# A change to a kernel

A Trainium2 kernel in Tile. Each change is traced through the code before it is run; then its result is given, and at the end why.

## The inputs

From the reference program:

~~~python
D_MODEL = 1024
BATCH = 1
SEQ = 512
DEPTH = 2
GRID_W = 64
CTX_LEN = 256
N_MIXERS = 4
GROUP_WIDTH = D_MODEL // N_MIXERS
HEAD_DIM = 64
A_HEADS = GROUP_WIDTH // HEAD_DIM
A_KV_HEADS = A_HEADS // 2
WINDOW = 128
BLK = 128
B_HEADS = GROUP_WIDTH // HEAD_DIM
B_QK_DIM = HEAD_DIM // 2
C_HEADS = GROUP_WIDTH // HEAD_DIM
RET_CHUNK = 128
D_HEADS = GROUP_WIDTH // HEAD_DIM
NA_ROWS = 8
NA_COLS = 16
NA_QCB = 16
NA_KCB = 2 * NA_QCB
D_FF = 4 * D_MODEL
ROPE_BASE = 10000.0
EPS = 1e-6
NEG_INF = -1e30
IN_WIDTHS = (A_HEADS * HEAD_DIM, A_KV_HEADS * HEAD_DIM, A_KV_HEADS * HEAD_DIM,
             2 * B_HEADS * B_QK_DIM, 2 * B_HEADS * B_QK_DIM, B_HEADS * HEAD_DIM,
             C_HEADS * HEAD_DIM, C_HEADS * HEAD_DIM, C_HEADS * HEAD_DIM, C_HEADS * HEAD_DIM,
             D_HEADS * HEAD_DIM, D_HEADS * HEAD_DIM, D_HEADS * HEAD_DIM)
IN_WIDTH = sum(IN_WIDTHS)
kernel_name = 'hybrid_parallel_heads_dit_block'
~~~

The reference program's inputs, by name, type and shape:

~~~text
x: float32 [1, 512, 1024]
c: float32 [1, 1024]
ctx: float32 [1, 256, 1024]
c_ctx: float32 [1024]
w_mod: float32 [2, 1024, 6144]
b_mod: float32 [2, 6144]
norm1_g: float32 [2, 1024]
norm2_g: float32 [2, 1024]
w_in: float32 [2, 1024, 3072]
w_out: float32 [2, 1024, 1024]
a_qnorm_g: float32 [2, 64]
a_knorm_g: float32 [2, 64]
a_sink: float32 [2, 4]
b_qnorm_g: float32 [2, 32]
b_knorm_g: float32 [2, 32]
b_lambda_q1: float32 [2, 32]
b_lambda_k1: float32 [2, 32]
b_lambda_q2: float32 [2, 32]
b_lambda_k2: float32 [2, 32]
b_subln_g: float32 [2, 64]
c_decay_fwd: float32 [2, 4]
c_decay_bwd: float32 [2, 4]
c_gn_g: float32 [2, 64]
d_qnorm_g: float32 [2, 64]
d_knorm_g: float32 [2, 64]
d_rpb: float32 [2, 4, 15, 31]
w_mlp1: float32 [2, 1024, 4096]
w_mlp2: float32 [2, 4096, 1024]
~~~

## The kernel

This version passes the check below. Parts that the changes do not touch are left out, as marked.

~~~python
import math
from contextlib import ExitStack
import numpy as np
import concourse.bass as bass
import concourse.tile as tile
from concourse import mybir
from concourse._compat import with_exitstack
F32 = mybir.dt.float32
F32R = mybir.dt.float32r
AF = mybir.ActivationFunctionType
OP = mybir.AluOpType
PSUM = bass.MemoryType.PSUM
D = 1024
NX = 512
NC_ = 256
NT = NX + NC_
DEPTH = 2
DFF = 4096
EPS = 1e-6
NEG = -1e30
KC = 8
SRC_COLS = {'a_q': 0, 'a_k': 256, 'a_v': 384, 'b_q': 512, 'b_k': 768, 'b_v': 1024,
# ... lines 23 to 25 left out
    def add(name, base, cols):
        t.append((name, [SRC_COLS[base] + c for c in cols]))
# ... lines 28 to 37 left out
TILES = in_tiles()
TIDX = {n: i for i, (n, _) in enumerate(TILES)}
COLS = ['n1'] * 8 + ['n2'] * 8 + ['bm'] * 48 + ['aq', 'ak', 'bq', 'bk', 'bs', 'cg', 'dq', 'dk']
CB = {'n1': 0, 'n2': 8, 'bm': 16}
for _i, _n in enumerate(COLS[64:]):
    CB[_n] = 64 + _i
NCOL = len(COLS)
PRE = ['ak', 'av', 'aq0', 'aq1']
LOADS = 'x0 x1 x2 x3 m0 x4 x5 x6 x7 w0 m1 m2 m3 w1 m4 m5 m6 m7'
AHEAD = 12
LAG = 1
TM = 3
LEAD0 = 0.25
LEAD1 = 0.35
MMB = 3
PTB = 2
PSB = 2
POB = 1
ZQ = 5
U3 = 17
MID = 14
WPRI = 15
PB = 7
PTS = 5
WR = 5
WB = 4
BOOST = 0
GRP = 3
CA = 38
CBB = 26
CC = 22
CD = 18
TAILC = 15e3
MODAT = [1, 2, 2, 2, 3, 3]
ORDER = ['a0 b0 b1 c0 c1 d0 d1'] * 2
def weave(units, ins, ats, cost_in, cost_at, tail, lead, boost, extra):
    n = len(units)
    ready = {}
    def fill_stream():
        for i, (x, u) in enumerate(units):
            g = ins[x](u)
            done = 0
            ex = extra(i)
            for c in ex:
                yield i
            try:
                while True:
                    done += next(g)
                    yield i + min(done / cost_in[x], 0.99)
            except StopIteration as e:
                ready[i] = e.value
            yield i + 1.0
        if tail is not None:
            done = 0
            for c in tail:
                done += c
                yield n + done / TAILC
        while True:
            yield 1e9
    fs = fill_stream()
    pos = 0.0
    for i, (x, u) in enumerate(units):
        while i not in ready:
            pos = next(fs)
        done = 0
        g = ats[x](u, *ready[i])
        while True:
            with boost():
                c = next(g, None)
            if c is None:
                break
            done += c
            goal = i + 1 + min(done / cost_at[x], 1.0) + lead
            while pos < goal:
                pos = next(fs)
    if tail is not None:
        for _ in tail:
            pass
@with_exitstack
def body(ctx: ExitStack, tc, A):
    nc = tc.nc
    V, S, G, T, SY = nc.vector, nc.scalar, nc.gpsimd, nc.tensor, nc.sync
    cons = ctx.enter_context(tc.tile_pool(name="cons", bufs=1))
    main = ctx.enter_context(tc.tile_pool(name="main", bufs=1))
    wp = ctx.enter_context(tc.tile_pool(name="wp", bufs=2))
    pp = ctx.enter_context(tc.tile_pool(name="pp", bufs=1, space=PSUM))
    dr = ctx.enter_context(tc.tile_pool(name="dr", bufs=1, space=bass.MemoryType.DRAM))
    cnt = [0]
    def nm(p):
        cnt[0] += 1
        return f"{p}{cnt[0]}"
    def psmm():
        return pp.tile([128, 512], F32, name=nm("mm"), tag="mm", bufs=MMB)
    def pst():
        return pp.tile([128, 512], F32, name=nm("pt"), tag="pt", bufs=PTB)
    def pso():
        return pp.tile([128, 512], F32, name=nm("po"), tag="po", bufs=POB)
    def pss():
        return pp.tile([128, 512], F32, name=nm("ps"), tag="ps", bufs=PSB)
    S.preload_act_table_set("natural_log_exp_and_others")
    ident = cons.tile([128, 128], F32, name="ident")
    SY.dma_start(out=ident, in_=A['ident'])
    gones = {}
    for G, w in ((1, D), (2, 64), (4, 32)):
        t = cons.tile([128, 128], F32, name=f"gones{G}")
        V.memset(t, 0.0)
        r = 128 // G
        for i in range(G):
            V.memset(t[r * i:r * i + r, r * i:r * i + r], 1.0 / w)
        gones[G] = t
    zcol = cons.tile([128, 1], F32, name="zcol")
    V.memset(zcol, 0.0)
    epsc = cons.tile([128, 1], F32, name="epsc")
    V.memset(epsc, EPS)
    colc = cons.tile([128, 2, NCOL], F32, name="colc")
    SY.dma_start(out=colc, in_=A['cols'])
    cc = cons.tile([128, 2, 8], F32, name="cc")
    SY.dma_start(out=cc, in_=A['cc'])
    rowb = cons.tile([128, 2, 12], F32, name="rowb")
    SY.dma_start(out=rowb, in_=A['rowb'][:, :, 0:12])
    ce = cons.tile([128, 2, 8], F32, name="ce")
    S.activation(ce, cc, AF.Exp, scale=-1.0)
    V.tensor_scalar(ce, ce, 1.0, None, op0=OP.add)
    V.reciprocal(ce, ce)
    sil = cons.tile([128, 8, 32], F32, name="sil")
    V.memset(sil, 0.0)
    V.tensor_tensor(sil[:, :, 0:2].rearrange("p k v -> p v k"), ce, cc, op=OP.mult)
    sel4 = cons.tile([128, 2], F32, name="sel4")
    for i in range(4):
        V.tensor_copy(sel4[32 * i:32 * i + 32], ident[32 * i:32 * i + 32, 32 * i:32 * i + 2])
    sel2 = cons.tile([128, 2, 2], F32, name="sel2")
    V.memset(sel2, 0.0)
    for v in range(2):
        V.memset(sel2[:, v, v:v + 1], 1.0)
    sel2r = cons.tile([128, 2, 2], F32R, name="sel2r")
    S.activation(sel2r, sel2, AF.Copy)
    def rstd(ps, sq, e3, n, G):
        for ap, s, l in ps:
            T.matmul(ap, lhsT=gones[G], rhs=sq[:, s:s + l], start=True, stop=True)
        rsqrt(ps, sq, e3, n)
    def rsqrt(ps, sq, e3, n):
        for ap, s, l in ps:
            S.activation(e3[:, s:s + l], ap, AF.Ln, bias=epsc)
        S.activation(e3[:, :n], e3[:, :n], AF.Exp, scale=-0.5)
        S.activation(sq[:, :n], e3[:, :n], AF.Square)
        for ap, s, l in ps:
            V.scalar_tensor_tensor(sq[:, s:s + l], ap, EPS, sq[:, s:s + l], op0=OP.add, op1=OP.mult)
        V.scalar_tensor_tensor(sq[:, :n], sq[:, :n], -3.0, e3[:, :n], op0=OP.add, op1=OP.mult)
    def split(src, hi, lo):
        S.activation(hi, src, AF.Copy)
        V.tensor_tensor(lo, src, hi.bitcast(F32), op=OP.subtract)
    def wload(src, k0=0, k1=8, dst=None):
        res = []
        for a in range(k0, k1, 4):
            n = min(4, k1 - a)
            r = wp.tile([128, 512], F32, name=nm("wr"), tag="wr", bufs=WR)[:, :128 * n]
            SY.dma_start(out=r, in_=src[:, 128 * a:128 * a + 128 * n])
            if dst is not None:
                hi, lo = dst
            else:
                hi = wp.tile([128, 512], F32R, name=nm("wh"), tag="wh", bufs=WB)
                lo = wp.tile([128, 512], F32R, name=nm("wl"), tag="wl", bufs=WB)
            with tc.high_priority(offset=WPRI):
                split(r, hi[:, :128 * n], lo[:, :128 * n])
            res += [(hi[:, 128 * k:128 * k + 128], lo[:, 128 * k:128 * k + 128]) for k in range(n)]
        return res
    xd = None
    def halves(n):
        r = [(0, 512)]
        if n > 512:
            r.append((512, n - 512))
        return r
    def drain(g):
        try:
            while True:
                next(g)
        except StopIteration as e:
            return e.value
    def gemm(w, act, parts):
        outs = [(psmm()[:, :l], s, l) for s, l in parts]
        for p, s, l in outs:
            for k, ((wh, wl), (ah, al)) in enumerate(zip(w, act)):
                T.matmul(p, lhsT=wh, rhs=ah[:, s:s + l], start=(k == 0), stop=False)
                T.matmul(p, lhsT=wh, rhs=al[:, s:s + l], start=False, stop=False)
                T.matmul(p, lhsT=wl, rhs=ah[:, s:s + l], start=False, stop=(k == len(act) - 1))
                if k % 2 == 1:
                    yield 6 * l * 0.43
        return outs
    def u3(p):
        return main.tile([128, 768], F32, name=nm(p), tag="u3", bufs=U3)
    def u3r(p):
        return main.tile([128, 768], F32R, name=nm(p), tag="u3", bufs=U3)
    def zq():
        return main.tile([128, 768], F32, name=nm("zq"), tag="zq", bufs=ZQ)
    def zm():
        return main.tile([128, 768], F32, name=nm("zm"), tag="zm", bufs=2)
    def mod_add(L, modc, p2, cs, n):
        V.tensor_tensor(modc[:, cs, :], p2[:, 0:2 * n].rearrange("p (j v) -> p j v", v=2),
                        colc[:, L, 16:64][:, cs].unsqueeze(2).to_broadcast([128, n, 2]), op=OP.add)
    def mod_mm(p, k, w):
        j = 32 * (k % 4)
        T.matmul(p[j:j + 32], lhsT=sil[:, k, :], rhs=w, start=(k < 4), stop=(k >= 4))
    def mod_cols(L, modc, p, p2, cs, n):
        row = zm()[:, 0:128 * n]
        S.activation(row, p, AF.Copy)
        for j in range(n):
            T.matmul(p2[:, 2 * j:2 * j + 2], lhsT=row[:, 128 * j:128 * j + 128], rhs=sel4, start=True, stop=True)
        mod_add(L, modc, p2, cs, n)
    def mods_first_load(pool, nb):
        res = []
        for a, l in ((0, 768), (768, 768), (1536, 512)):
            r = u3("w0") if nb % 2 else pool.tile([128, 768], F32, name=nm("w0"), tag="P", bufs=PB)
            SY.dma_start(out=r[:, :l], in_=A['wmod0'][nb, :, a:a + l])
            res += [r[:, c:c + 256] for c in range(0, l, 256)]
        return res
    def mods_first(modc, nb, w):
        p = pst()
        for k in range(8):
            mod_mm(p[:, 0:256], k, w[k])
        mod_cols(0, modc, p[:, 0:256], p[:, 256:260], slice(nb, nb + 9, 8), 2)
    def mods_pe(L, modc, blocks):
        for nb in blocks:
            p = psmm()
            for k in range(8):
                r = wp.tile([128, 512], F32, name=nm("wr"), tag="wr", bufs=WR)
                SY.dma_start(out=r, in_=A['wmod'][L, nb, k // 2][:, 512 * (k % 2):512 * (k % 2) + 512])
                mod_mm(p, k, r)
                yield 215
            mod_cols(L, modc, p, pst(), slice(4 * nb, 4 * nb + 4), 4)
            yield 200
    def mods_dve(L, modc, blocks, pool):
        for nb in blocks:
            acc = pool.tile([128, 2, 512], F32, name=nm("acc"), tag="acc", bufs=1)
            for kk in range(4):
                for j in range(2):
                    r = pool.tile([128, 512], F32, name=nm("wm"), tag="wm", bufs=2)
                    SY.dma_start(out=r, in_=A['wmod'][L, nb, kk, :, 512 * j:512 * j + 512])
                    k = 2 * kk + j
                    for v in range(2):
                        if k == 0:
                            V.tensor_scalar(acc[:, v], r, sil[:, k, v:v + 1], None, op0=OP.mult)
                        else:
                            V.scalar_tensor_tensor(acc[:, v], r, sil[:, k, v:v + 1], acc[:, v], op0=OP.mult, op1=OP.add)
                if kk < 3:
                    yield 0
            p = pst()
            for v in range(2):
                parts = [main.tile([128, 768], F32R, name=nm("az"), tag="zq", bufs=ZQ)[:, 0:512] for _ in range(2)]
                split(acc[:, v], *parts)
                for i, a in enumerate(parts):
                    T.matmul(p[0:2, :], lhsT=sel2r[:, v, :], rhs=a, start=(v == i == 0), stop=(v == i == 1))
            row = zm()[0:2, 0:512]
            S.activation(row, p[0:2, :], AF.Copy)
            p2 = pst()
            for j in range(4):
                T.transpose(p2[:, 2 * j:2 * j + 2], row[:, 128 * j:128 * j + 128], ident[0:2, 0:2])
            mod_add(L, modc, p2, slice(4 * nb, 4 * nb + 4), 4)
            yield 0
    def sqacc(acc, x, s, l, first):
        c = slice(s, s + l)
        if first:
            S.activation(acc[:, c], x[:, c], AF.Square)
        else:
            sq = zq()
            S.activation(sq[:, :l], x[:, c], AF.Square)
            V.tensor_tensor(acc[:, c], acc[:, c], sq[:, :l], op=OP.add)
    def nacc():
        return u3("nacc")
    def gains(gs, modc, base, gcol, k, n):
        V.tensor_scalar(gs[:, k:k + n], modc[:, base + 8 + k:base + 8 + k + n, :], 1.0, -0.5, op0=OP.add, op1=OP.mult)
        V.tensor_tensor(gs[:, k:k + n], gs[:, k:k + n], gcol[:, k:k + n].unsqueeze(2).to_broadcast([128, n, 2]), op=OP.mult)
    def norm_stat(acc, s, l):
        y = zm()
        rstd([(pss()[:, :l], 0, l)], acc[:, s:s + l], y, l, 1)
        return acc[:, s:s + l]
    def norm_chunk(h, k, x, y, gs, modc, base, s, l, v):
        c = slice(s, s + l)
        sh = modc[:, base + k, v:v + 1]
        u = zq()
        V.scalar_tensor_tensor(u[:, :l], x[:, c], gs[:, k, v:v + 1], y, op0=OP.mult, op1=OP.mult)
        S.activation(h[k][0][:, c], u[:, :l], AF.Identity, bias=sh)
        V.scalar_tensor_tensor(h[k][1][:, c], u[:, :l], sh, h[k][0][:, c].bitcast(F32), op0=OP.add, op1=OP.subtract)
    def norm_group(h, xts, y, gs, modc, base, s, l, v):
        for k in range(KC):
            norm_chunk(h, k, xts[k], y, gs, modc, base, s, l, v)
            yield
    def htile(p):
        return main.tile([128, 770], F32R, name=nm(p), tag="h", bufs=16)
    def htiles():
        return [(htile("hh"), htile("hl")) for _ in range(KC)]
    def gstile():
        return cons.tile([128, 8, 2], F32, name=nm("gs"), tag="gs", bufs=2)
    def mods_mlp(pool):
        yield from mods_dve(0, modcs[0], (10, 11), pool)
        yield from mods_dve(1, modcs[1], range(12), pool)
    LATCTX = [(0, 512, 0), (512, 256, 1)]
    modcs = [cons.tile([128, 48, 2], F32, name=f"modc{L}") for L in range(DEPTH)]
    for L in range(DEPTH):
        last = L == DEPTH - 1
        nq = NX if last else NT
# ... lines 338 to 340 left out
        modc = modcs[L]
        att = ExitStack()
        ap_ = att.enter_context(tc.tile_pool(name=f"att{L}", bufs=1))
        if L == 0:
            xts = [None] * 8
            xsrc = A['xT']
            w0, pw, pre = {}, {}, {}
            ms = [pss()[:, :l] for _, l, _ in LATCTX]
            def load(what, i):
                if what == 'x':
                    xts[i] = u3("x")
                    SY.dma_start(out=xts[i], in_=A['xT'][:, i, :])
                    sq = zq()
                    S.activation(sq, xts[i], AF.Square)
                    for p, (s, l, _) in zip(ms, LATCTX):
                        T.matmul(p, lhsT=gones[1], rhs=sq[:, s:s + l], start=(i == 0), stop=(i == 7))
                elif what == 'm':
                    w0[i] = mods_first_load(ap_, i)
                else:
                    for j, n in enumerate(PRE):
                        dst = None
                        if i == 1 and j % 2 == 0:
                            t = ap_.tile([128, 1024], F32R, name=nm("wg"), tag="grp", bufs=GRP)
                            dst = t[:, 0:512], t[:, 512:1024]
                        elif i == 1:
                            dst = [ap_.tile([128, 512], F32R, name=nm("wg"), tag="PT", bufs=PTS) for _ in range(2)]
                        pw[n] = pw.get(n, []) + wload(A['win'][0, TIDX[n]], 4 * i, 4 * i + 4, dst)
            def pre_gemm(k, names):
                ah, al = h[k]
                for n in names:
                    wh, wl = pw[n][k]
                    for p, s, l in pre[n]:
                        T.matmul(p, lhsT=wh, rhs=ah[:, s:s + l], start=(k == 0 and s == 0), stop=False)
                        T.matmul(p, lhsT=wh, rhs=al[:, s:s + l], start=False, stop=False)
                        T.matmul(p, lhsT=wl, rhs=ah[:, s:s + l], start=False, stop=(k == 7 and (s == 0 or n in PRE[1::2])))
            order = [(c[0], int(c[1])) for c in LOADS.split()]
            for c in order[:AHEAD]:
                load(*c)
# ... lines 379 to 381 left out
            y = nacc()
            rsqrt([(p, s, l) for p, (s, l, _) in zip(ms, LATCTX)], y, zm(), NT)
            z, zr = zm(), main.tile([128, 768], F32R, name=nm("zr"), tag="zm", bufs=2)
            V.memset(z[:, 0:512], 0.0)
            S.activation(zr[:, 0:512], z[:, 0:512], AF.Copy)
            for i, n in enumerate(PRE):
                if i % 2 == 0:
# ... lines 389 to 408 left out
        def col(n):
            return cl[:, CB[n]:CB[n] + 1]
        gsc = cons.tile([128, 8], F32, name=nm("gsc"), tag="gsc", bufs=2)
        GI = {}
# ... lines 413 to 418 left out
        SY.dma_start(out=lv[:, 0:128], in_=A['rowb'][:, L, 12:140])
        ls = cons.tile([128, 3], F32, name=nm("ls"), tag="ls", bufs=2)
# ... lines 421 to 425 left out
        nlam = cons.tile([128, 1], F32, name=nm("nlam"), tag="nlam", bufs=2)
        V.tensor_scalar(nlam, ls[:, 2:3], -1.0, None, op0=OP.mult)
        lg = cons.tile([128, 8], F32, name=nm("lg"), tag="lg", bufs=2)
        lsg_emit(nc, cons, nm, rb[:, 4:12], lg)
        nlg = cons.tile([128, 8], F32, name=nm("nlg"), tag="nlg", bufs=2)
        V.tensor_scalar(nlg, lg, -1.0, None, op0=OP.mult)
        of = [None] * 8
        def oft(c):
            of[c] = u3("of")
            return of[c]
        def inproj(name, n):
            if name in pre:
                return pre.pop(name)
            return (yield from gemm(wload(A['win'][L, TIDX[name]]), h, halves(n)))
        def perm(ap):
            return ap[:, 0:512].rearrange("p (b r c) -> p r b c", b=4, r=8, c=16)
        def nat(ap):
            return ap.rearrange("p (r b c) -> p r b c", b=4, r=8, c=16)
        HALF = (slice(0, 64), slice(64, 128))
        def qstack(t, n):
            st = (u3r("qs"), u3r("qs"))
            for h, x in enumerate(st):
                a, b = HALF[h], HALF[1 - h]
                S.activation(x[a, :n], t[a, :n], AF.Copy)
                V.tensor_tensor(x[b, :n], t[a, :n], x[a, :n].bitcast(F32), op=OP.subtract)
            return st
        def kstack(t, n):
            st, lo = (u3r("ks"), u3r("ks")), u3r("kl")
            for h, x in enumerate(st):
                a, b = HALF[h], HALF[1 - h]
                S.activation(x[a, :n], t[a, :n], AF.Copy)
                SY.dma_start(out=x[b, :n].bitcast(F32), in_=x[a, :n].bitcast(F32))
                V.tensor_tensor(lo[a, :n], t[a, :n], x[a, :n].bitcast(F32), op=OP.subtract)
            return st, lo
        def parts(t, n):
            hi, lo = u3r("qh"), u3r("ql")
            split(t[:, :n], hi[:, :n], lo[:, :n])
            return hi, lo
        def ropetab(kind):
            t = ap_.tile([128, 2, 512], F32, name=nm("rt"), tag="grp", bufs=GRP)
            SY.dma_start(out=t, in_=A['rope' + kind])
            return t
        def qk(out, name, n, G, tab=None, gc=None, mask=None, permute=False):
            ps = yield from inproj(name, n)
            sq, t = zq(), zq()
            for p, s, l in ps:
                if permute and s == 0:
                    S.activation(perm(sq), nat(p), AF.Square)
                else:
                    S.activation(sq[:, s:s + l], p, AF.Square)
            for p, s, l in ps:
                if tab is not None and s == 0:
                    S.activation(t[:, 0:512], p, AF.Copy, scale=gc)
                    sh = zq()
                    V.stream_shuffle(sh[:, 0:512], t[:, 0:512], mask)
                    V.tensor_tensor(t[:, 0:512], t[:, 0:512], tab[:, 0], op=OP.mult)
                    V.tensor_tensor(sh[:, 0:512], sh[:, 0:512], tab[:, 1], op=OP.mult)
                    V.tensor_tensor(t[:, 0:512], t[:, 0:512], sh[:, 0:512], op=OP.add)
                elif permute and s == 0:
                    S.activation(perm(t), nat(p), AF.Copy, scale=gc)
                else:
                    S.activation(t[:, s:s + l], p, AF.Copy, scale=gc)
            yield 0
            rstd(ps, sq, zq(), n, G)
            yield n * 1.7
            V.tensor_tensor(t[:, :n], t[:, :n], sq[:, :n], op=OP.mult)
            r = out(t, n)
            yield 0
            return r
        def vt(name, permute=False):
            ps = yield from inproj(name, NT)
            raw = zq()
            for p, s, l in ps:
                if permute and s == 0:
                    S.activation(perm(raw), nat(p), AF.Copy)
                else:
                    S.activation(raw[:, s:s + l], p, AF.Copy)
            vv = ap_.tile([128, 2, 6, 128], F32R, name=nm("vv"), tag="v", bufs=2)
            for s, l in halves(NT):
                p = pst()
                j0, nj = s // 128, l // 128
                for j in range(nj):
                    T.transpose(p[:, 128 * j:128 * j + 128], raw[:, s + 128 * j:s + 128 * j + 128], ident)
                pv = p[:, :l].rearrange("p (j h c) -> p h j c", h=2, c=64)
                split(pv, vv[:, :, j0:j0 + nj, 0:64], vv[:, :, j0:j0 + nj, 64:128])
                yield l
            return vv
        def qkmm(o, q, k, h, qs, ks, keys_first):
            (kd, kl), a = k, HALF[h]
            for i, (x, y) in enumerate(((q[h][:, qs], kd[h][:, ks]), (q[h][a, qs], kl[a, ks]))):
                if keys_first:
                    x, y = y, x
                T.matmul(o, lhsT=x, rhs=y, start=(i == 0), stop=(i == 1))
        def pvmm(po, c0, l, vv, hh, t, ph, pl, start, stop):
            if stop:
                T.matmul(po[0:64, c0:c0 + l], lhsT=vv[:, hh, t, 0:64], rhs=pl, start=False, stop=False)
            T.matmul(po[:, c0:c0 + l], lhsT=vv[:, hh, t], rhs=ph, start=start, stop=stop)
            if not stop:
                T.matmul(po[0:64, c0:c0 + l], lhsT=vv[:, hh, t, 0:64], rhs=pl, start=False, stop=False)
        def evac_t(po, l):
            ev = ap_.tile([64, 512], F32, name=nm("ev"), tag="PT", bufs=PTS)
            S.activation(ev[:, :l], po[64:128, :l], AF.Copy)
            return ev
        def ptile():
            return ap_.tile([128, 768], F32, name=nm("P"), tag="P", bufs=PB)
        def smalls():
            return cons.tile([128, 16], F32, name=nm("sm"), tag="sm", bufs=8)
        def ptt():
            return (ap_.tile([128, 512], F32R, name=nm("pth"), tag="PT", bufs=PTS),
                    ap_.tile([128, 512], F32R, name=nm("ptl"), tag="PT", bufs=PTS))
        def rowmax(dst, src, init, acc):
            V.tensor_tensor_reduce(dst, src, zcol.to_broadcast([128, src.shape[-1]]), 1.0, init, OP.add, OP.max, acc)
        def band_pair(items, sinks):
# ... lines 539 to 545 left out
            for i, (n, q, k, h, mask) in enumerate(items):
                win = [] if n >= 4 else [t for t in (n - 1, n, n + 1) if 0 <= t < 4]
                w = 128 * len(win)
                P = ptile()
# ... lines 550 to 571 left out
        nblk = 4 if last else 6
# ... lines 573 to 575 left out
        def grptile():
            return ap_.tile([128, 1024], F32, name=nm("gp"), tag="grp", bufs=GRP)
        def in_a(_):
            tab = ropetab('A')
            k = yield from qk(kstack, 'ak', NT, 2, tab, GI['ak'], m16)
            v = yield from vt('av')
            q = []
            for r in range(2):
                q.append((yield from qk(qstack, f'aq{r}', nq, 2, tab, GI['aq'], m16)))
            return q, k, v
# ... lines 586 to 617 left out
        def headnorm(raw, n):
            sq = zm()
            S.activation(sq[:, :n], raw[:, :n], AF.Square)
            rstd([(pss()[:, :l], s, l) for s, l in halves(n)], sq, zm(), n, 2)
            return sq
        def in_b(u):
            if u == 0:
                tabs['b'] = ropetab('B')
            tab = tabs['b']
            k = yield from qk(parts, f'bk{u}', NT, 4, tab, GI['bk'], m8)
            v = yield from vt(f'bv{u}')
            q = yield from qk(parts, f'bq{u}', nq, 4, tab, GI['bq'], m8)
            return q, k, v
        def at_b(u, q, k, v):
            vv = v
            raw = oft(2 + u)
            for hh in range(2):
                st = []
# ... lines 636 to 644 left out
                for n2 in range(nblk // 2):
# ... lines 646 to 648 left out
                    for n in (2 * n2, 2 * n2 + 1):
# ... lines 650 to 655 left out
                        for j in range(2):
                            P = ptile()
# ... lines 658 to 665 left out
                        for j in range(2):
                            S.activation(Pj[j][:, :nk], Pj[j][:, :nk], AF.Exp, bias=sm[:, 6 + j:7 + j], accum_out=sm[:, 4 + j:5 + j])
                        V.reciprocal(sm[:, 8:10], sm[:, 4:6])
                        V.tensor_scalar(sm[:, 10:11], sm[:, 9:10], nlam, None, op0=OP.mult)
                        S.activation(Pj[0][:, :nk], Pj[0][:, :nk], AF.Copy, scale=sm[:, 8:9])
                        V.scalar_tensor_tensor(Pj[0][:, :nk], Pj[1][:, :nk], sm[:, 10:11], Pj[0][:, :nk], op0=OP.mult, op1=OP.add)
                        Ps.append(Pj[0])
                        yield 330
                    po = pso()
# ... lines 675 to 688 left out
                    ev = evac_t(po, 256)
                    V.tensor_tensor(raw[rows, 256 * n2:256 * n2 + 256], po[0:64, 0:256], ev[:, 0:256], op=OP.add)
            sq = headnorm(raw, nq)
            V.scalar_tensor_tensor(raw[:, :nq], raw[:, :nq], GI['bs'], sq[:, :nq], op0=OP.mult, op1=OP.mult)
        def cqk(out, name, n, sc):
            ps = yield from inproj(name, n)
            t = zq()
            for p, s, l in ps:
                S.activation(t[:, s:s + l], p, AF.Copy, scale=sc)
            return out(t, n)
        def ctables(hd):
            lf, nlb = lg[:, hd:hd + 1], nlg[:, 4 + hd:5 + hd]
            tb = grptile()
            tx = ap_.tile([128, 2, 512], F32, name=nm("tx"), tag="grp", bufs=GRP)
# ... lines 703 to 737 left out
        def at_c(u, q, k, v, gt, nxt):
            vv = v
            raw = oft(4 + u)
            for hh in range(2):
# ... lines 742 to 746 left out
                for part in range(1 if last else 2):
# ... lines 748 to 751 left out
                    for i, t in enumerate(kts):
# ... lines 753 to 760 left out
                        P = ptile()
# ... lines 762 to 766 left out
                    ev = evac_t(po, l)
                    V.tensor_tensor(raw[rows, qs], po[0:64, :l], ev[:, :l], op=OP.add)
            V.tensor_tensor(gt[:, :nq], gt[:, :nq], raw[:, :nq], op=OP.mult)
            sq = headnorm(raw, nq)
            V.tensor_tensor(raw[:, :nq], gt[:, :nq], sq[:, :nq], op=OP.mult)
        def in_d(u):
            k = yield from qk(kstack, f'dk{u}', NT, 2, None, GI['dk'], None, True)
            v = yield from vt(f'dv{u}', True)
            q = yield from qk(qstack, f'dq{u}', nq, 2, None, GI['dq'], None, True)
            return q, k, v
# ... lines 777 to 826 left out
        xnew = [None] * 8
        def out_ac():
            osp = []
            for c in range(6):
                hi, lo = htile("oh"), htile("ol")
                split(of[c][:, :nq], hi[:, :nq], lo[:, :nq])
                osp.append((hi, lo))
            for m in range(8):
                xr = u3("xr")
                SY.dma_start(out=xr[:, :nq], in_=xsrc[:, m, :nq])
                ps = yield from gemm(wload(A['wout'][L, m], 0, 6), osp, halves(nq))
                xnew[m] = u3("x")
                for p, s, l in ps:
                    V.scalar_tensor_tensor(xnew[m][:, s:s + l], p, modc[:, 16 + m, s // 512:s // 512 + 1], xr[:, s:s + l],
                                           op0=OP.mult, op1=OP.add)
                yield 0
        units = [(x[0], int(x[1])) for x in ORDER[L].split()]
        ins = {'a': in_a, 'b': in_b, 'c': in_c, 'd': in_d}
        ats = {'a': at_a, 'b': at_b, 'c': at_c, 'd': at_d}
        per = (7800 if not last else 5200)
        cost_in = {'a': 4.2 * per, 'b': 3.2 * per, 'c': 4.1 * per, 'd': 3.2 * per}
        cost_at = {x: c * (.82 if last else 1) for x, c in {'a': CA * 1e3, 'b': CBB * 1e3, 'c': CC * 1e3, 'd': CD * 1e3}.items()}
        weave(units, ins, ats, cost_in, cost_at, out_ac(), [LEAD0, LEAD1][L], lambda: tc.high_priority(offset=BOOST),
              lambda i: mods_pe(0, modc, [4 + j for j in range(6) if MODAT[j] == i]) if L == 0 else ())
        att.close()
        mlp = ExitStack()
        mp = mlp.enter_context(tc.tile_pool(name=f"mlp{L}", bufs=1))
        def midt(p):
            return mp.tile([128, 768], F32R, name=nm(p), tag="mid", bufs=MID)
# ... lines 856 to 860 left out
        xts = xnew
# ... lines 862 to 865 left out
        ms = [pss()[:, :l] for _, l, _ in parts]
        for m in range(8):
            ps = drain(gemm(wload(A['wout'][L, m], 6, 8), osp, halves(nq)))
            hi, lo = htile("hh"), htile("hl")
            h2.append((hi, lo))
            sq = zq()
            for (p, _, _), mp_, (s, l, v) in zip(ps, ms, parts):
# ... lines 873 to 875 left out
                V.scalar_tensor_tensor(lo[:, s:s + l], xx, gs2[:, m, v:v + 1], hi[:, s:s + l].bitcast(F32), op0=OP.mult, op1=OP.subtract)
                S.activation(sq[:, s:s + l], xx, AF.Square)
                T.matmul(mp_, lhsT=gones[1], rhs=sq[:, s:s + l], start=(m == 0), stop=(m == 7))
            split(modc[:, 24 + m, :], hi[:, nq:nq + 2], lo[:, nq:nq + 2])
        y2 = nacc()
        rsqrt([(p, s, l) for p, (s, l, _) in zip(ms, parts)], y2, zm(), nq)
        if not last:
            xd = dr.tile([128, 8, 768], F32, name="xd")
        md = mods_mlp(mp) if L == 0 else iter(())
        pend = iter(())
        for Q in range(4):
            mid = []
            for f in range(8):
# ... lines 889 to 891 left out
                b1 = cons.tile([128, 2], F32, name=nm("b1"), tag="b1", bufs=4)
# ... lines 893 to 935 left out
def lsg_emit(nc, pool, nm, src, dst):
    V, S = nc.vector, nc.scalar
    n = src.shape[-1]
    def t(p):
        return pool.tile([128, n], F32, name=nm(p), tag="lsg", bufs=8)
    e, s, q, r = t("le"), t("ls"), t("lq"), t("lr")
    V.tensor_scalar(s, src, -1.0, None, op0=OP.mult)
    V.tensor_tensor(s, s, src, op=OP.min)
    S.activation(e, s, AF.Exp)
    V.tensor_scalar(s, e, 2.0, None, op0=OP.add)
    V.reciprocal(s, s)
    V.tensor_tensor(s, s, e, op=OP.mult)
    V.tensor_tensor(q, s, s, op=OP.mult)
# ... lines 949 to 951 left out
        V.tensor_tensor(r, r, q, op=OP.mult)
        V.tensor_scalar(r, r, 2.0 / (2 * i + 1), None, op0=OP.add)
    V.tensor_tensor(r, r, s, op=OP.mult)
    V.tensor_scalar(s, src, 0.0, None, op0=OP.min)
    V.tensor_tensor(dst, s, r, op=OP.subtract)
def _consts():
# ... lines 958 to 961 left out
    def rope(dh, reps):
# ... lines 963 to 973 left out
        return np.ascontiguousarray(np.stack([np.tile(cos, (reps, 1)), np.tile(sin, (reps, 1))], 1))
# ... lines 975 to 986 left out
def _dbias_index():
    bad = 15 * 31
    qr, qc = np.arange(128) // 16, np.arange(128) % 16
    def blk(n, t):
        kr, kc = np.arange(128) // 16, np.arange(128) % 16 + 16 * t
        qcol = qc + 16 * n
        cs = np.clip(qcol - 8, 0, 48)
        dr = kr[None, :] - qr[:, None] + 7
        dc = np.clip(kc[None, :] - qcol[:, None] + 15, 0, 30)
        ok = (kc[None, :] >= cs[:, None]) & (kc[None, :] < cs[:, None] + 16)
        return np.where(ok, dr * 31 + dc, bad)
    return np.concatenate([blk(0, 0), blk(0, 1), blk(1, 0), blk(1, 1), blk(1, 2), blk(3, 2), blk(3, 3)], 1)
def _pack(inp):
# ... lines 1000 to 1016 left out
    w1 = g['w_mlp1'].reshape(DEPTH, 8, 128, 32, 128).transpose(0, 3, 2, 1, 4)
    a['w1'] = np.ascontiguousarray(w1).reshape(DEPTH, 32, 128, 1024)
    w2 = g['w_mlp2'].reshape(DEPTH, 4, 8, 128, 8, 128).transpose(0, 1, 4, 3, 2, 5)
    a['w2'] = np.ascontiguousarray(w2).reshape(DEPTH, 4, 8, 128, 1024)
    wm = g['w_mod'].reshape(DEPTH, 4, 2, 128, 12, 512).transpose(0, 4, 1, 3, 2, 5)
    a['wmod'] = np.ascontiguousarray(wm).reshape(DEPTH, 12, 4, 128, 1024)
    w0 = g['w_mod'][0, :, :2048].reshape(8, 128, 8, 256).transpose(2, 1, 0, 3)
    w0 = w0.reshape(2, 4, 128, 8, 2, 128).transpose(1, 4, 2, 3, 0, 5)
    a['wmod0'] = np.ascontiguousarray(w0).reshape(8, 128, 2048)
    cols = np.zeros((128, DEPTH, NCOL), f)
    for l in range(DEPTH):
# ... lines 1028 to 1030 left out
        for n, src, d in (('aq', 'a_qnorm_g', 64), ('ak', 'a_knorm_g', 64), ('bq', 'b_qnorm_g', 32), ('bk', 'b_knorm_g', 32)):
            v = g[src][l]
            cols[:, l, CB[n]] = np.tile(v, 128 // d)
        for n, src in (('bs', 'b_subln_g'), ('cg', 'c_gn_g'), ('dq', 'd_qnorm_g'), ('dk', 'd_knorm_g')):
            cols[:, l, CB[n]] = np.tile(g[src][l], 2)
# ... lines 1036 to 1044 left out
def kernel(**inputs):
# ... lines 1046 to 1048 left out
    arrays, A = {}, {}
    for n, a in _pack(inputs).items():
        a = np.ascontiguousarray(a)
        arrays[f"in_{n}_dram"] = a
        A[n] = nc.dram_tensor(f"in_{n}_dram", a.shape, mybir.dt.from_np(a.dtype), kind="ExternalInput").ap()
    A['out'] = nc.dram_tensor("out_0_dram", (128, 8, NX), F32, kind="ExternalOutput").ap()
# ... lines 1055 to 1060 left out
~~~

## The check

Each version is built for the chip and then run in the instruction-level simulator with its race detector on. The run must end, and the outputs must be finite and agree with the reference within bounds. A version can fail by a data race, a semaphore race, a deadlock, NaN or inf, wrong values, a read of memory that it has not written, or a refusal by the build. The simulator fills memory that was never written with NaN and refuses most reads of bytes that still belong to an earlier tile. Tile gives a tile its slot at its first write; tiles of one tag take their slots in the order in which the code first writes them, while other ready work may be reordered; a deadlock over slots is found when the kernel is built. The race detector takes semaphore waits and drains, with what follows from them, as order. Queue order serves between TensorE's matmuls and transposes, except in the row-tile case below; on another engine it does not order a compute instruction's write after an earlier compute instruction's read, whatever the distance. It also counts as data races, when nothing orders them, two engines on one PSUM bank and 32-partition quadrant, reads included; two matmuls from different row tiles of one tiling mode into one bank and quadrant; and two Pool instructions in which different Q7 cores both read or both write the same 16 partitions, the cores being counted from each operand's start partition. A wait on an engine's compute instruction covers its earlier compute instructions. Most reads of SBUF or PSUM bytes last written under another tensor's name are refused, padding included.

## Change 1, to the kernel above

~~~diff
--- before.py
+++ after.py
@@ -42,13 +42,14 @@
 for _i, _n in enumerate(COLS[64:]):
     CB[_n] = 64 + _i
 NCOL = len(COLS)
-PRE = ['ak', 'av', 'aq0', 'aq1']
-LOADS = 'x0 x1 x2 x3 m0 x4 x5 x6 x7 w0 m1 m2 m3 w1 m4 m5 m6 m7'
+PRE = ['ak', 'av']
+LOADS = 'x0 x1 x2 x3 x4 x5 x6 x7 m0 w0 m1 m2 m3 w1 m4 m5 m6 m7'
 AHEAD = 12
 LAG = 1
-TM = 3
-LEAD0 = 0.25
-LEAD1 = 0.35
+TM = 1
+RT = 'pt'
+LEAD0 = 0.35
+LEAD1 = 0.5
 MMB = 3
 PTB = 2
 PSB = 2
@@ -56,30 +57,31 @@
 ZQ = 5
 U3 = 17
 MID = 14
-WPRI = 15
+WPRI = 30
 PB = 7
 PTS = 5
 WR = 5
 WB = 4
 BOOST = 0
 GRP = 3
-CA = 38
-CBB = 26
-CC = 22
-CD = 18
-TAILC = 15e3
-MODAT = [1, 2, 2, 2, 3, 3]
+CA0 = 38
+CB0 = 24
+CC0 = 18
+CD0 = 16
+CA1 = 34
+CB1 = 20
+CC1 = 18
+CD1 = 11
+TAILC = 1e4
+MP = 8
 ORDER = ['a0 b0 b1 c0 c1 d0 d1'] * 2
-def weave(units, ins, ats, cost_in, cost_at, tail, lead, boost, extra):
+def weave(units, ins, ats, cost_in, cost_at, tail, lead, boost):
     n = len(units)
     ready = {}
     def fill_stream():
         for i, (x, u) in enumerate(units):
             g = ins[x](u)
             done = 0
-            ex = extra(i)
-            for c in ex:
-                yield i
             try:
                 while True:
                     done += next(g)
@@ -137,14 +139,23 @@
     S.preload_act_table_set("natural_log_exp_and_others")
     ident = cons.tile([128, 128], F32, name="ident")
     SY.dma_start(out=ident, in_=A['ident'])
-    gones = {}
-    for G, w in ((1, D), (2, 64), (4, 32)):
-        t = cons.tile([128, 128], F32, name=f"gones{G}")
+    gones = cons.tile([128, 128], F32, name="gones")
+    V.memset(gones, 1.0 / D)
+    gmean = {}
+    for w in (64, 32):
+        t = cons.tile([128, 32], F32, name=f"gmean{w}")
         V.memset(t, 0.0)
-        r = 128 // G
-        for i in range(G):
-            V.memset(t[r * i:r * i + r, r * i:r * i + r], 1.0 / w)
-        gones[G] = t
+        for g in range(128 // w):
+            V.memset(t[w * g:w * g + w, w // 32 * g:w // 32 * g + w // 32], 1.0 / w)
+        gmean[w] = t
+    spread = cons.tile([128, 3, 128], F32R, name="spread")
+    with tc.tile_pool(name="sp0", bufs=1) as sp0:
+        t = sp0.tile([128, 3, 128], F32, name="spread0")
+        V.memset(t, 0.0)
+        for j in range(3):
+            V.tensor_copy(t[32 * j:32 * j + 32, j].rearrange("p (g c) -> p g c", c=32),
+                          ident[32 * j:32 * j + 32, 32 * j:32 * j + 4].unsqueeze(2).to_broadcast([32, 4, 32]))
+        S.activation(spread, t, AF.Copy)
     zcol = cons.tile([128, 1], F32, name="zcol")
     V.memset(zcol, 0.0)
     epsc = cons.tile([128, 1], F32, name="epsc")
@@ -159,9 +170,10 @@
     S.activation(ce, cc, AF.Exp, scale=-1.0)
     V.tensor_scalar(ce, ce, 1.0, None, op0=OP.add)
     V.reciprocal(ce, ce)
-    sil = cons.tile([128, 8, 32], F32, name="sil")
-    V.memset(sil, 0.0)
-    V.tensor_tensor(sil[:, :, 0:2].rearrange("p k v -> p v k"), ce, cc, op=OP.mult)
+    silp = cons.tile([128, 48], F32, name="silp")
+    V.memset(silp, 0.0)
+    sil = silp[:, 0:16].rearrange("p (k v) -> p k v", v=2)
+    V.tensor_tensor(sil.rearrange("p k v -> p v k"), ce, cc, op=OP.mult)
     sel4 = cons.tile([128, 2], F32, name="sel4")
     for i in range(4):
         V.tensor_copy(sel4[32 * i:32 * i + 32], ident[32 * i:32 * i + 32, 32 * i:32 * i + 2])
@@ -171,17 +183,30 @@
         V.memset(sel2[:, v, v:v + 1], 1.0)
     sel2r = cons.tile([128, 2, 2], F32R, name="sel2r")
     S.activation(sel2r, sel2, AF.Copy)
-    def rstd(ps, sq, e3, n, G):
+    def rstd(ps, sq, n, w, rr, add=None):
+        nb = n // 256
+        pm = ps[-1][0][0:32 * nb, 0:256]
+        for j in range(nb):
+            pj = pm[32 * j:32 * j + 32]
+            T.matmul(pj, lhsT=gmean[w], rhs=sq[:, 256 * j:256 * j + 256], start=True, stop=add is None)
+            for i in range(0 if add is None else 2):
+                T.matmul(pj[:, 128 * i:128 * i + 128], lhsT=add[:, 8 * j + 4 * i:8 * j + 4 * i + 32], rhs=ident, start=False, stop=(i == 1))
+        q, e3 = sq[0:32 * nb, 0:256], sq[0:32 * nb, 256:512]
+        rsqrt([(pm, 0, 256)], q, e3, 256, add is None)
+        rr = rr[0:32 * nb]
+        split(q, rr[:, 0:256], rr[:, 256:512])
+        for j in range(nb):
+            p, s, _ = ps[j // 2]
+            c = 256 * j - s
+            for i in range(2):
+                T.matmul(p[:, c:c + 256], lhsT=spread[0:32 * nb, j], rhs=rr[:, 256 * i:256 * i + 256], start=(i == 0), stop=(i == 1))
+    def rsqrt(ps, sq, e3, n, eps=True):
         for ap, s, l in ps:
-            T.matmul(ap, lhsT=gones[G], rhs=sq[:, s:s + l], start=True, stop=True)
-        rsqrt(ps, sq, e3, n)
-    def rsqrt(ps, sq, e3, n):
-        for ap, s, l in ps:
-            S.activation(e3[:, s:s + l], ap, AF.Ln, bias=epsc)
+            S.activation(e3[:, s:s + l], ap, AF.Ln, bias=(epsc if eps else zcol)[0:ap.shape[0]])
         S.activation(e3[:, :n], e3[:, :n], AF.Exp, scale=-0.5)
         S.activation(sq[:, :n], e3[:, :n], AF.Square)
         for ap, s, l in ps:
-            V.scalar_tensor_tensor(sq[:, s:s + l], ap, EPS, sq[:, s:s + l], op0=OP.add, op1=OP.mult)
+            V.scalar_tensor_tensor(sq[:, s:s + l], ap, EPS if eps else 0.0, sq[:, s:s + l], op0=OP.add, op1=OP.mult)
         V.scalar_tensor_tensor(sq[:, :n], sq[:, :n], -3.0, e3[:, :n], op0=OP.add, op1=OP.mult)
     def split(src, hi, lo):
         S.activation(hi, src, AF.Copy)
@@ -236,7 +261,7 @@
                         colc[:, L, 16:64][:, cs].unsqueeze(2).to_broadcast([128, n, 2]), op=OP.add)
     def mod_mm(p, k, w):
         j = 32 * (k % 4)
-        T.matmul(p[j:j + 32], lhsT=sil[:, k, :], rhs=w, start=(k < 4), stop=(k >= 4))
+        T.matmul(p[j:j + 32], lhsT=silp[:, 2 * k:2 * k + 32], rhs=w, start=(k < 4), stop=(k >= 4))
     def mod_cols(L, modc, p, p2, cs, n):
         row = zm()[:, 0:128 * n]
         S.activation(row, p, AF.Copy)
@@ -255,16 +280,19 @@
         for k in range(8):
             mod_mm(p[:, 0:256], k, w[k])
         mod_cols(0, modc, p[:, 0:256], p[:, 256:260], slice(nb, nb + 9, 8), 2)
-    def mods_pe(L, modc, blocks):
-        for nb in blocks:
+    def mods_pe(modc):
+        for hb in range(12):
+            r = []
+            for kk in range(4):
+                r.append(wp.tile([128, 512], F32, name=nm("wr"), tag="wr", bufs=WR))
+                SY.dma_start(out=r[kk], in_=A['wmodh'][hb, kk])
             p = psmm()
             for k in range(8):
-                r = wp.tile([128, 512], F32, name=nm("wr"), tag="wr", bufs=WR)
-                SY.dma_start(out=r, in_=A['wmod'][L, nb, k // 2][:, 512 * (k % 2):512 * (k % 2) + 512])
-                mod_mm(p, k, r)
-                yield 215
-            mod_cols(L, modc, p, pst(), slice(4 * nb, 4 * nb + 4), 4)
-            yield 200
+                mod_mm(p[:, 0:256], k, r[k // 2][:, 256 * (k % 2):256 * (k % 2) + 256])
+            mod_cols(0, modc, p[:, 0:256], p[:, 256:260], slice(16 + 2 * hb, 18 + 2 * hb), 2)
+            yield
+        while True:
+            yield
     def mods_dve(L, modc, blocks, pool):
         for nb in blocks:
             acc = pool.tile([128, 2, 512], F32, name=nm("acc"), tag="acc", bufs=1)
@@ -308,7 +336,9 @@
         V.tensor_tensor(gs[:, k:k + n], gs[:, k:k + n], gcol[:, k:k + n].unsqueeze(2).to_broadcast([128, n, 2]), op=OP.mult)
     def norm_stat(acc, s, l):
         y = zm()
-        rstd([(pss()[:, :l], 0, l)], acc[:, s:s + l], y, l, 1)
+        p = pss()[:, :l]
+        T.matmul(p, lhsT=gones, rhs=acc[:, s:s + l], start=True, stop=True)
+        rsqrt([(p, 0, l)], acc[:, s:s + l], y, l)
         return acc[:, s:s + l]
     def norm_chunk(h, k, x, y, gs, modc, base, s, l, v):
         c = slice(s, s + l)
@@ -345,15 +375,12 @@
             xts = [None] * 8
             xsrc = A['xT']
             w0, pw, pre = {}, {}, {}
-            ms = [pss()[:, :l] for _, l, _ in LATCTX]
+            acc1 = nacc()
             def load(what, i):
                 if what == 'x':
                     xts[i] = u3("x")
                     SY.dma_start(out=xts[i], in_=A['xT'][:, i, :])
-                    sq = zq()
-                    S.activation(sq, xts[i], AF.Square)
-                    for p, (s, l, _) in zip(ms, LATCTX):
-                        T.matmul(p, lhsT=gones[1], rhs=sq[:, s:s + l], start=(i == 0), stop=(i == 7))
+                    sqacc(acc1, xts[i], 0, NT, i == 0)
                 elif what == 'm':
                     w0[i] = mods_first_load(ap_, i)
                 else:
@@ -372,15 +399,16 @@
                     for p, s, l in pre[n]:
                         T.matmul(p, lhsT=wh, rhs=ah[:, s:s + l], start=(k == 0 and s == 0), stop=False)
                         T.matmul(p, lhsT=wh, rhs=al[:, s:s + l], start=False, stop=False)
-                        T.matmul(p, lhsT=wl, rhs=ah[:, s:s + l], start=False, stop=(k == 7 and (s == 0 or n in PRE[1::2])))
+                        T.matmul(p, lhsT=wl, rhs=ah[:, s:s + l], start=False, stop=(k == 7 and (s == 0 or n in PRE[1::2] + PRE[-1:])))
             order = [(c[0], int(c[1])) for c in LOADS.split()]
             for c in order[:AHEAD]:
                 load(*c)
             order = order[AHEAD:]
             h = htiles()
             gs = gstile()
-            y = nacc()
-            rsqrt([(p, s, l) for p, (s, l, _) in zip(ms, LATCTX)], y, zm(), NT)
+            y = acc1
+            for s, l, _ in LATCTX:
+                norm_stat(acc1, s, l)
             z, zr = zm(), main.tile([128, 768], F32R, name=nm("zr"), tag="zm", bufs=2)
             V.memset(z[:, 0:512], 0.0)
             S.activation(zr[:, 0:512], z[:, 0:512], AF.Copy)
@@ -430,10 +458,13 @@
         nlg = cons.tile([128, 8], F32, name=nm("nlg"), tag="nlg", bufs=2)
         V.tensor_scalar(nlg, lg, -1.0, None, op0=OP.mult)
         of = [None] * 8
+        modp = mods_pe(modc)
         def oft(c):
             of[c] = u3("of")
             return of[c]
         def inproj(name, n):
+            for _ in range(L == 0 and MP <= TIDX[name] < MP + 12):
+                next(modp)
             if name in pre:
                 return pre.pop(name)
             return (yield from gemm(wload(A['win'][L, TIDX[name]]), h, halves(n)))
@@ -486,9 +517,12 @@
                 else:
                     S.activation(t[:, s:s + l], p, AF.Copy, scale=gc)
             yield 0
-            rstd(ps, sq, zq(), n, G)
-            yield n * 1.7
-            V.tensor_tensor(t[:, :n], t[:, :n], sq[:, :n], op=OP.mult)
+            if RT != 'mm':
+                ps = [((pst() if RT == 'pt' else pss())[:, :l], s, l) for s, l in halves(n)]
+            rstd(ps, sq, n, 128 // G, main.tile([128, 768], F32R, name=nm("rr"), tag="zq", bufs=ZQ))
+            yield n * 1.3
+            for p, s, l in ps:
+                V.tensor_tensor(t[:, s:s + l], t[:, s:s + l], p, op=OP.mult)
             r = out(t, n)
             yield 0
             return r
@@ -615,11 +649,12 @@
                         c = 256 * g + 128 * r
                         V.tensor_tensor(o[r][64 * g:64 * g + 64, 128 * n:128 * n + 128], po[0:64, c:c + 128],
                                         ev[:, c:c + 128], op=OP.add)
-        def headnorm(raw, n):
+        def headnorm(raw, n, add=None):
             sq = zm()
             S.activation(sq[:, :n], raw[:, :n], AF.Square)
-            rstd([(pss()[:, :l], s, l) for s, l in halves(n)], sq, zm(), n, 2)
-            return sq
+            ps = [(pss()[:, :l], s, l) for s, l in halves(n)]
+            rstd(ps, sq, n, 64, main.tile([128, 768], F32R, name=nm("rr"), tag="zm", bufs=2), add)
+            return ps
         def in_b(u):
             if u == 0:
                 tabs['b'] = ropetab('B')
@@ -631,6 +666,7 @@
         def at_b(u, q, k, v):
             vv = v
             raw = oft(2 + u)
+            l0 = cons.tile([128, 6, 2], F32, name=nm("l0"), tag="l0", bufs=2)
             for hh in range(2):
                 st = []
                 for j in range(2):
@@ -664,10 +700,10 @@
                         V.tensor_scalar(sm[:, 6:8], sm[:, 2:4] if lo_k == 0 else sm[:, 0:2], -1.0, None, op0=OP.mult)
                         yield 330
                         for j in range(2):
-                            S.activation(Pj[j][:, :nk], Pj[j][:, :nk], AF.Exp, bias=sm[:, 6 + j:7 + j], accum_out=sm[:, 4 + j:5 + j])
-                        V.reciprocal(sm[:, 8:10], sm[:, 4:6])
-                        V.tensor_scalar(sm[:, 10:11], sm[:, 9:10], nlam, None, op0=OP.mult)
-                        S.activation(Pj[0][:, :nk], Pj[0][:, :nk], AF.Copy, scale=sm[:, 8:9])
+                            S.activation(Pj[j][:, :nk], Pj[j][:, :nk], AF.Exp, bias=sm[:, 6 + j:7 + j],
+                                         accum_out=sm[:, 4:5] if j else l0[:, n, hh:hh + 1])
+                        V.reciprocal(sm[:, 9:10], sm[:, 4:5])
+                        V.tensor_scalar(sm[:, 10:11], sm[:, 9:10], nlam, l0[:, n, hh:hh + 1], op0=OP.mult, op1=OP.mult)
                         V.scalar_tensor_tensor(Pj[0][:, :nk], Pj[1][:, :nk], sm[:, 10:11], Pj[0][:, :nk], op0=OP.mult, op1=OP.add)
                         Ps.append(Pj[0])
                         yield 330
@@ -688,8 +724,12 @@
                         yield 1080
                     ev = evac_t(po, 256)
                     V.tensor_tensor(raw[rows, 256 * n2:256 * n2 + 256], po[0:64, 0:256], ev[:, 0:256], op=OP.add)
-            sq = headnorm(raw, nq)
-            V.scalar_tensor_tensor(raw[:, :nq], raw[:, :nq], GI['bs'], sq[:, :nq], op0=OP.mult, op1=OP.mult)
+            lsq = cons.tile([128, 56], F32, name=nm("lsq"), tag="lsq", bufs=1)
+            V.memset(lsq, 0.0)
+            S.activation(lsq[:, 0:4 * nblk].rearrange("p (n h c) -> p n h c", h=2, c=2),
+                         l0[:, 0:nblk].unsqueeze(3).to_broadcast([128, nblk, 2, 2]), AF.Square, scale=EPS ** 0.5)
+            for p, s, l in headnorm(raw, nq, lsq):
+                V.scalar_tensor_tensor(raw[:, s:s + l], raw[:, s:s + l], GI['bs'], p, op0=OP.mult, op1=OP.mult)
         def cqk(out, name, n, sc):
             ps = yield from inproj(name, n)
             t = zq()
@@ -767,8 +807,8 @@
                     ev = evac_t(po, l)
                     V.tensor_tensor(raw[rows, qs], po[0:64, :l], ev[:, :l], op=OP.add)
             V.tensor_tensor(gt[:, :nq], gt[:, :nq], raw[:, :nq], op=OP.mult)
-            sq = headnorm(raw, nq)
-            V.tensor_tensor(raw[:, :nq], gt[:, :nq], sq[:, :nq], op=OP.mult)
+            for p, s, l in headnorm(raw, nq):
+                V.tensor_tensor(raw[:, s:s + l], gt[:, s:s + l], p, op=OP.mult)
         def in_d(u):
             k = yield from qk(kstack, f'dk{u}', NT, 2, None, GI['dk'], None, True)
             v = yield from vt(f'dv{u}', True)
@@ -845,9 +885,8 @@
         ats = {'a': at_a, 'b': at_b, 'c': at_c, 'd': at_d}
         per = (7800 if not last else 5200)
         cost_in = {'a': 4.2 * per, 'b': 3.2 * per, 'c': 4.1 * per, 'd': 3.2 * per}
-        cost_at = {x: c * (.82 if last else 1) for x, c in {'a': CA * 1e3, 'b': CBB * 1e3, 'c': CC * 1e3, 'd': CD * 1e3}.items()}
-        weave(units, ins, ats, cost_in, cost_at, out_ac(), [LEAD0, LEAD1][L], lambda: tc.high_priority(offset=BOOST),
-              lambda i: mods_pe(0, modc, [4 + j for j in range(6) if MODAT[j] == i]) if L == 0 else ())
+        cost_at = {x: c * 1e3 for x, c in zip('abcd', [[CA0, CB0, CC0, CD0], [CA1, CB1, CC1, CD1]][L])}
+        weave(units, ins, ats, cost_in, cost_at, out_ac(), [LEAD0, LEAD1][L], lambda: tc.high_priority(offset=BOOST))
         att.close()
         mlp = ExitStack()
         mp = mlp.enter_context(tc.tile_pool(name=f"mlp{L}", bufs=1))
@@ -875,7 +914,7 @@
                 S.activation(hi[:, s:s + l], xx, AF.Copy, scale=gs2[:, m, v:v + 1])
                 V.scalar_tensor_tensor(lo[:, s:s + l], xx, gs2[:, m, v:v + 1], hi[:, s:s + l].bitcast(F32), op0=OP.mult, op1=OP.subtract)
                 S.activation(sq[:, s:s + l], xx, AF.Square)
-                T.matmul(mp_, lhsT=gones[1], rhs=sq[:, s:s + l], start=(m == 0), stop=(m == 7))
+                T.matmul(mp_, lhsT=gones, rhs=sq[:, s:s + l], start=(m == 0), stop=(m == 7))
             split(modc[:, 24 + m, :], hi[:, nq:nq + 2], lo[:, nq:nq + 2])
         y2 = nacc()
         rsqrt([(p, s, l) for p, (s, l, _) in zip(ms, parts)], y2, zm(), nq)
@@ -1020,6 +1059,8 @@
     a['w2'] = np.ascontiguousarray(w2).reshape(DEPTH, 4, 8, 128, 1024)
     wm = g['w_mod'].reshape(DEPTH, 4, 2, 128, 12, 512).transpose(0, 4, 1, 3, 2, 5)
     a['wmod'] = np.ascontiguousarray(wm).reshape(DEPTH, 12, 4, 128, 1024)
+    wh = g['w_mod'][0, :, 2048:5120].reshape(4, 2, 128, 12, 256).transpose(3, 0, 2, 1, 4)
+    a['wmodh'] = np.ascontiguousarray(wh).reshape(12, 4, 128, 512)
     w0 = g['w_mod'][0, :, :2048].reshape(8, 128, 8, 256).transpose(2, 1, 0, 3)
     w0 = w0.reshape(2, 4, 128, 8, 2, 128).transpose(1, 4, 2, 3, 0, 5)
     a['wmod0'] = np.ascontiguousarray(w0).reshape(8, 128, 2048)
~~~

### Trace

1. The diff in order.
 - Constants: `PRE` is cut to two names, `LOADS` is reordered, `TM=1`, `RT='pt'`, `WPRI=30`, `MP=8`; `weave` loses `extra`.
 - Constants in SBUF: `gones` becomes one [128,128] tile. New are `gmean[64]` and `gmean[32]` [128,32], `spread` [128,3,128] F32R through the short pool `sp0`, and `silp` [128,48] with `sil` a view of it.
 - `rstd` puts group means into `32*nb` PSUM partitions x 256, takes the root there and spreads it back by matmul; `rsqrt` gains `eps`.
 - `mods_pe` works on 12 half blocks from the new DRAM array `wmodh`, advanced from `inproj`.
 - The first norm uses `sqacc(acc1...)` and `norm_stat`.
 - `qk` takes tag `pt` for the spread result, and `rr` sits in `zq`.
 - `headnorm` returns PSUM parts and may take `add`.
 - `at_b` keeps `l0`, leaves P0 unscaled and builds `lsq` [128,56].
 - `_pack` adds `wmodh`.

2. Modulation operands. `silp[:, 2 * k:2 * k + 32]` ends at 32 for k=0, 40 for k=4 and 46 for k=7, within 48. Columns 0 and 1 of each slice are the two vectors; the other 30 are later k values or zeros, all written. Rows 2..31 of each 32-row output therefore hold finite extras. `sel4` has ones only at rows 32i and 32i+1, so these are multiplied by zero and add nothing.

3. `wmodh`. Columns 2048:5120 are 3072 wide, viewed as (4,2,128,12,256) and transposed to (hb,kk,p,half,256). The matmul for k reads `r[k // 2]` at half `k % 2`, which is row block k. hb=0 writes `modc` 16:18, hb=5 writes 26:28, hb=11 writes 38:40. `mods_mlp` still fills blocks 10 and 11, columns 40..47. Are all twelve trips made? The widths total 3072, so there are 24 tiles, and `MP <= TIDX < 20` picks twelve of them. All units pass through `inproj` before the tail reads `modc[:, 16+m]`. Four `wr` tiles are held at once out of five, so no slot wait closes on itself.

4. `mod_cols(... p[:, 256:260] ...)` writes the bank just read at 0:256. Each two-column matmul has start=True and clears written-bits of the bank, but the 0:256 groups have ended and clearing leaves data alone. ScalarE's read of `p` feeds `row`, which those matmuls read, so the order follows from data.

5. First norm. `x0` squares into `acc1` with `first` true; x1..x7 add through `zq`. `norm_stat` then multiplies each of (0,512) and (512,256) by `gones` = 1/1024 and overwrites the same columns. The prefix of twelve loads holds the same items as before. `u3` then holds eight x, `acc1` and three for m1, which is 12 of 17. The lines that assign `pre` are left out, so they are not judged.

6. `rstd` for n=768. `nb=3`, and `pm` is partitions 0:96, columns 0:256 of the second part. j=0,1,2 write partitions 0:32, 32:64, 64:96, each a separate quadrant with K=128, so one row tile. Start bits in one quadrant do not clear another's. For n=512, `nb=2` and `pm` lies in the only part. `q` is sq columns 0:256 and `e3` 256:512; sq is input to the mean matmuls, but ScalarE's first write of e3 needs `pm`, made by all of them.

7. The spread. For j=0 and j=1 the output is part 0 columns 0:256 and 256:512; for j=2 it is part 1 columns 0:256, over `pm`. Its rhs `rr` comes after the VectorE read of `pm`, so the overwrite is ordered. j=1's start clears the bits of j=0's finished group, not its data. `lhsT=spread[0:32 * nb, j]` covers all 96 rows, nonzero only at rows 32j..32j+3. So the other rows must be finite: zero times NaN is NaN. That makes every row of `pm` matter.

8. Rows of `pm` without `add`. `gmean[64]` fills columns 0:2 and 2:4; columns 4:32 are zero. `gmean[32]` fills columns 0..3. Rows 4..31 of each 32 come out as exactly 0. `rsqrt` then uses bias `epsc`: Ln(1e-6) is finite, the root is finite, and q and its split are finite. In `qk`, `at_c` and the like this holds.

9. `add` shape and mapping. Largest slice: j=2, i=1 gives 20:52 within 56. Column 4n+2h+c for n=2j+i transposes through `ident` to row 2h+c, which matches `gmean[64]`'s two columns per head. The formula mean(o²)+EPS·l0² equals l0² times the old argument, so leaving P0 unscaled cancels, with `sm[:,10]` = nlam·l0/l1. Rows 0..3 are right.

10. Rows 4..31 with `add`. Does every one get a positive value? `V.memset(lsq, 0.0)` then `lsq[:, 0:4 * nblk]` is filled. At L=0, `nblk=6`, so columns 0..23 are positive and 24..55 are zero.
 - j=0, i=0 reads 0:32: rows 24..31 get 0.
 - j=1, i=0 reads 8:40: rows 16..31 get 0.
 - j=2, i=1 reads 20:52: rows 4..31 get 0.
 The `gmean` term for these rows is also 0, as in step 8, so `pm` is exactly 0 there.

11. What follows from that 0. The call is `rsqrt([(pm, 0, 256)], q, e3, 256, add is None)`, hence eps=False: `bias=(epsc if eps else zcol)`, with `zcol` zero. ScalarE computes Ln(0), whose mathematical value is minus infinity. The Trainium skill says a zero argument after the affine takes the function's special result; it does not list Ln's. With -inf, Exp with scale -0.5 gives +inf, Square gives +inf, and `ap` + 0.0 times it is 0·inf = NaN in `q`. `split` copies NaN to `rr`.

12. Is the NaN masked? The spread contracts all 96 rows; row 31 of block 0 has weight 0, but 0·NaN is NaN, and it reaches all 128 output partitions in columns 0:128. Rows 4..31 of block 2 cover columns 128:256, and rows 16..31 of block 1 cover the first half as well. Since the same rr columns 0:256 serve every j, the whole of `raw` is poisoned. At L=1, nblk=4 leaves columns 16..55 zero, with the same result.

13. Remaining places. `qk` holds two `pt` tiles of two; their release is a VectorE multiply needing no new slot, so the cycle does not form. `headnorm` holds two `ps` and two `zm` without a yield. `tensor_scalar` with `nlam` and `l0` has two fp32 pointer scalars. `scalar_tensor_tensor` has only one PSUM tensor. `l0` columns are written for every n<nblk and both hh before the Square.

14. Weighing. Nothing found earlier breaks ordering, slots or legality. The zero rows in the `add` path are present on every schedule, in the first `at_b` to reach its headnorm; the only doubt is whether the simulator's Ln(0) is infinite. The forecast is an infinity, then NaN, in that path.

Verdict before the run: it produces NaN or inf (chance of passing: 10 in 100).

### Result

The version produced NaN or inf.

~~~text
NonfiniteError: dt.float32@ps582_2724_set:[[512, 96], [1, 256]]_acted has 13824 nonfinite elements, 56.25%
~~~

## Trying a fix

Steps 10 and 11 found this. The zero columns leave 8, 12, 16, 20, 24 and 28 zero rows over the six slices: 108 x 128 = 13824 of 96 x 256 elements, 56.25%. The unused columns of `lsq` need a positive finite value such as 1.0; `spread` gives them weight zero.

~~~diff
--- before.py
+++ after.py
@@ -726,5 +726,5 @@
                     V.tensor_tensor(raw[rows, 256 * n2:256 * n2 + 256], po[0:64, 0:256], ev[:, 0:256], op=OP.add)
             lsq = cons.tile([128, 56], F32, name=nm("lsq"), tag="lsq", bufs=1)
-            V.memset(lsq, 0.0)
+            V.memset(lsq, 1.0)
             S.activation(lsq[:, 0:4 * nblk].rearrange("p (n h c) -> p n h c", h=2, c=2),
                          l0[:, 0:nblk].unsqueeze(3).to_broadcast([128, nblk, 2, 2]), AF.Square, scale=EPS ** 0.5)
~~~

Rows 4..31 of each block now receive 1.0 or a positive EPS·l0² term, so Ln, Exp and Square stay finite and the zero weights of `spread` drop them. Rows 0..3 read only filled columns, for `nblk` 6 and 4 alike, so wanted values do not change. No tile or instruction is added. What remains is a fault that the early stop hid, in later units, the tail or layer 1; the trace found none there. Chance of passing: 88 in 100.

The patched version passed the check.

The run confirms that a positive filler in the spare columns of `lsq` ends the stop, and that the units, the tail and layer 1 after it also pass; the patched version was not run on a chip. The patch cures the fault: Ln no longer meets zero there, and `spread` gives those rows weight zero. It adds no order and gives up no part of the change.

## Why change 1 failed

Every row that a logarithm reads needs a positive argument, the padding rows included: the message names the activation's own result (`_acted`) as nonfinite, before `spread` is reached, and a zero weight later does not mask an infinity or NaN either. Before the change, `rsqrt` always used `bias=epsc`, which kept the argument positive.

Whether a chip is harmed stays unclear: the Trainium skill says that a zero input takes a special result set per function.

The trace in hindsight. The forecast was right. Steps 10 and 11 decided it. The first run settles the doubt left in step 14: the simulator makes Ln(0) nonfinite. The spread of NaN to all of `raw` in step 12 lies after the stop and was not run. Step 3 takes the 24 tiles from the widths because the lines of `in_tiles` are left out; the pass of the patched version is consistent with it.

To carry over. When a change pads a matmul operand with zeros and drops the epsilon added before a logarithm, check the padding rows as well as the useful ones: a zero weight downstream does not mask an infinity or NaN.
